# Moving the operand transposes for attention q/k, the mixer output and the second-norm input from TensorE to VectorE block transposes

A Trainium2 kernel in Tile, reviewed for correctness before it was run.

## The reference

~~~python
import math
import jax
import jax.numpy as jnp
from jax import lax
import numpy as np
D_MODEL = 2048
BATCH = 1
SEQ = 256
DEPTH = 1
A_HEADS = 4
A_QK_DIM = 256
A_V_DIM = 512
A_CONV = 4
CHUNK = 128
B_HEADS = 8
B_HEAD_DIM = 128
Q_BLOCK = 128
D_FF = 5632
FFN_CONV = 3
EPS = 1e-6
A_QK = A_HEADS * A_QK_DIM
A_V = A_HEADS * A_V_DIM
B_QK = B_HEADS * 2 * B_HEAD_DIM
B_V = B_HEADS * 2 * B_HEAD_DIM
SPLIT_SIZES = (2 * A_QK, A_V, A_V, 2 * A_HEADS, B_QK, B_QK, B_V, D_MODEL, D_MODEL)
P_IN = sum(SPLIT_SIZES)
kernel_name = 'hybrid_mlstm_diffattn_convffn'
def rmsnorm(x, g):
    xf = x.astype(jnp.float32)
    y = xf * lax.rsqrt(jnp.mean(xf * xf, axis=-1, keepdims=True) + EPS)
    return (y * g.astype(jnp.float32)).astype(x.dtype)
def causal_dwconv(x, w, b):
    k_w = w.shape[0]
    s = x.shape[1]
    xp = jnp.pad(x, ((0, 0), (k_w - 1, 0), (0, 0)))
    y = b + xp[:, 0:s, :] * w[0]
    for j in range(1, k_w):
        y = y + xp[:, j:j + s, :] * w[j]
    return y
def alibi_slopes(n):
    return jnp.asarray(2.0 ** (-8.0 * np.arange(1, n + 1) / n), dtype=jnp.float32)
def mlstm_chunkwise(q, k, v, i_pre, f_pre):
    bsz, nh, s, dk = q.shape
    dv = v.shape[-1]
    nc = s // CHUNK
    def to_chunks(a):
        a = a.reshape((bsz, nh, nc, CHUNK) + a.shape[3:])
        return jnp.moveaxis(a, 2, 0)
    logf = jax.nn.log_sigmoid(f_pre)
    logi = i_pre
    tril = jnp.tril(jnp.ones((CHUNK, CHUNK), dtype=bool))
    def step(carry, inp):
        c_st, n_st, m_st = carry
        qc, kc, vc, li, lf = inp
        b = jnp.cumsum(lf, axis=-1)
        dmat = jnp.where(tril, b[..., :, None] - b[..., None, :] + li[..., None, :], -jnp.inf)
        inter = b + m_st[..., None]
        m_t = jnp.maximum(jnp.max(dmat, axis=-1), inter)
        w_in = jnp.exp(dmat - m_t[..., None])
        g_inter = jnp.exp(inter - m_t)
        p = jnp.einsum('bhtd,bhsd->bhts', qc, kc) * w_in
        num = jnp.einsum('bhts,bhsv->bhtv', p, vc) + g_inter[..., None] * jnp.einsum('bhtd,bhdv->bhtv', qc, c_st)
        den = jnp.sum(p, axis=-1) + g_inter * jnp.einsum('bhtd,bhd->bht', qc, n_st)
        h = num / jnp.maximum(jnp.abs(den), jnp.exp(-m_t))[..., None]
        b_last = b[..., -1]
        ws = b_last[..., None] - b + li
        m_new = jnp.maximum(b_last + m_st, jnp.max(ws, axis=-1))
        decay = jnp.exp(b_last + m_st - m_new)
        ws = jnp.exp(ws - m_new[..., None])
        c_new = decay[..., None, None] * c_st + jnp.einsum('bhs,bhsd,bhsv->bhdv', ws, kc, vc)
        n_new = decay[..., None] * n_st + jnp.einsum('bhs,bhsd->bhd', ws, kc)
        return (c_new, n_new, m_new), h
    init = (jnp.zeros((bsz, nh, dk, dv), jnp.float32),
            jnp.zeros((bsz, nh, dk), jnp.float32),
            jnp.zeros((bsz, nh), jnp.float32))
    _, h = lax.scan(step, init, (to_chunks(q), to_chunks(k), to_chunks(v), to_chunks(logi), to_chunks(logf)))
    h = jnp.moveaxis(h, 0, 2)
    return h.reshape(bsz, nh, s, dv)
def diff_attention(q, k, v, lam, lam_init, subln_g):
    bsz, nh, s = q.shape[:3]
    nb = s // Q_BLOCK
    slopes = alibi_slopes(nh)[:, None, None, None]
    pos = jnp.arange(s)
    scale = B_HEAD_DIM ** -0.5
    qb = jnp.moveaxis(q.reshape(bsz, nh, nb, Q_BLOCK, 2, B_HEAD_DIM), 2, 0)
    def block(args):
        qblk, i = args
        t = i * Q_BLOCK + jnp.arange(Q_BLOCK)
        dist = t[:, None] - pos[None, :]
        logits = jnp.einsum('bhqcd,bhkcd->bhcqk', qblk, k) * scale - slopes * dist.astype(jnp.float32)
        logits = jnp.where(dist >= 0, logits, -jnp.inf)
        p = jax.nn.softmax(logits, axis=-1)
        a = p[:, :, 0] - lam * p[:, :, 1]
        return jnp.einsum('bhqk,bhkv->bhqv', a, v)
    o = lax.map(block, (qb, jnp.arange(nb)))
    o = rmsnorm(o, subln_g) * (1.0 - lam_init)
    o = jnp.transpose(o, (1, 0, 3, 2, 4))
    return o.reshape(bsz, s, nh * 2 * B_HEAD_DIM)
def setup_inputs(seed: int = 0) -> dict:
    key = jax.random.key(seed)
    ks = jax.random.split(key, 20)
    f32 = jnp.float32
    nrm = lambda kk, shape: jax.random.normal(kk, shape, dtype=f32)
    x = nrm(ks[0], (BATCH, SEQ, D_MODEL))
    norm1_g = 1.0 + 0.02 * nrm(ks[1], (DEPTH, D_MODEL))
    w_in = nrm(ks[2], (DEPTH, D_MODEL, P_IN)) * D_MODEL ** -0.5
    i_bias = 0.1 * nrm(ks[3], (DEPTH, A_HEADS))
    f_bias = jnp.linspace(3.0, 6.0, A_HEADS, dtype=f32)[None, :] + 0.1 * nrm(ks[4], (DEPTH, A_HEADS))
    if_bias = jnp.concatenate([i_bias, f_bias], axis=-1)
    qk_conv_w = nrm(ks[5], (DEPTH, A_CONV, 2 * A_QK)) * A_CONV ** -0.5
    qk_conv_b = 0.02 * nrm(ks[6], (DEPTH, 2 * A_QK))
    mlstm_norm_g = 1.0 + 0.02 * nrm(ks[7], (DEPTH, A_V))
    q_norm_g = 1.0 + 0.02 * nrm(ks[8], (DEPTH, B_HEAD_DIM))
    k_norm_g = 1.0 + 0.02 * nrm(ks[9], (DEPTH, B_HEAD_DIM))
    diff_lambda = 0.1 * nrm(ks[10], (DEPTH, 4, B_HEAD_DIM))
    subln_g = 1.0 + 0.02 * nrm(ks[11], (DEPTH, 2 * B_HEAD_DIM))
    w_out = nrm(ks[12], (DEPTH, D_MODEL, D_MODEL)) * D_MODEL ** -0.5
    norm2_g = 1.0 + 0.02 * nrm(ks[13], (DEPTH, D_MODEL))
    w_up = nrm(ks[14], (DEPTH, D_MODEL, 2 * D_FF)) * D_MODEL ** -0.5
    ffn_conv_w = nrm(ks[15], (DEPTH, FFN_CONV, 2 * D_FF)) * FFN_CONV ** -0.5
    ffn_conv_b = 0.02 * nrm(ks[16], (DEPTH, 2 * D_FF))
    w_down = nrm(ks[17], (DEPTH, D_FF, D_MODEL)) * D_FF ** -0.5
    return {'x': x, 'norm1_g': norm1_g, 'w_in': w_in, 'if_bias': if_bias,
            'qk_conv_w': qk_conv_w, 'qk_conv_b': qk_conv_b, 'mlstm_norm_g': mlstm_norm_g,
            'q_norm_g': q_norm_g, 'k_norm_g': k_norm_g, 'diff_lambda': diff_lambda,
            'subln_g': subln_g, 'w_out': w_out, 'norm2_g': norm2_g, 'w_up': w_up,
            'ffn_conv_w': ffn_conv_w, 'ffn_conv_b': ffn_conv_b, 'w_down': w_down}
def reference(x, norm1_g, w_in, if_bias, qk_conv_w, qk_conv_b, mlstm_norm_g, q_norm_g, k_norm_g,
              diff_lambda, subln_g, w_out, norm2_g, w_up, ffn_conv_w, ffn_conv_b, w_down):
    f32 = jnp.float32
    bsz, s, _ = x.shape
    split_idx = np.cumsum(SPLIT_SIZES)[:-1].tolist()
    for l in range(DEPTH):
        h = rmsnorm(x, norm1_g[l])
        proj = h @ w_in[l]
        a_qk, a_v, a_o, a_if, b_q, b_k, b_v, g_a, g_b = jnp.split(proj, split_idx, axis=-1)
        qk = jax.nn.silu(causal_dwconv(a_qk, qk_conv_w[l], qk_conv_b[l]))
        a_q, a_k = jnp.split(qk, 2, axis=-1)
        q_m = a_q.reshape(bsz, s, A_HEADS, A_QK_DIM).transpose(0, 2, 1, 3).astype(f32) * (A_QK_DIM ** -0.5)
        k_m = a_k.reshape(bsz, s, A_HEADS, A_QK_DIM).transpose(0, 2, 1, 3).astype(f32)
        v_m = a_v.reshape(bsz, s, A_HEADS, A_V_DIM).transpose(0, 2, 1, 3).astype(f32)
        gates = (a_if + if_bias[l]).astype(f32).reshape(bsz, s, 2, A_HEADS)
        i_pre = gates[:, :, 0].transpose(0, 2, 1)
        f_pre = gates[:, :, 1].transpose(0, 2, 1)
        h_m = mlstm_chunkwise(q_m, k_m, v_m, i_pre, f_pre)
        h_m = rmsnorm(h_m, mlstm_norm_g[l].reshape(A_HEADS, 1, A_V_DIM))
        h_m = h_m.transpose(0, 2, 1, 3).reshape(bsz, s, A_V)
        y_a = jax.nn.sigmoid(a_o) * h_m.astype(x.dtype)
        q_d = rmsnorm(b_q.reshape(bsz, s, B_HEADS, 2, B_HEAD_DIM).astype(f32), q_norm_g[l]).transpose(0, 2, 1, 3, 4)
        k_d = rmsnorm(b_k.reshape(bsz, s, B_HEADS, 2, B_HEAD_DIM).astype(f32), k_norm_g[l]).transpose(0, 2, 1, 3, 4)
        v_d = b_v.reshape(bsz, s, B_HEADS, 2 * B_HEAD_DIM).transpose(0, 2, 1, 3).astype(f32)
        lam_init = 0.8 - 0.6 * math.exp(-0.3 * l)
        lp = diff_lambda[l].astype(f32)
        lam = jnp.exp(jnp.sum(lp[0] * lp[1])) - jnp.exp(jnp.sum(lp[2] * lp[3])) + lam_init
        y_b = diff_attention(q_d, k_d, v_d, lam, lam_init, subln_g[l]).astype(x.dtype)
        y = jax.nn.sigmoid(g_a) * y_a + jax.nn.sigmoid(g_b) * y_b
        x = x + y @ w_out[l]
        h = rmsnorm(x, norm2_g[l])
        u = causal_dwconv(h @ w_up[l], ffn_conv_w[l], ffn_conv_b[l])
        u_g, u_v = jnp.split(u, 2, axis=-1)
        x = x + (jax.nn.silu(u_g) * u_v) @ w_down[l]
    return x
_drawn_inputs = setup_inputs
def setup_inputs(seed=0):
    import zlib
    import numpy as np
    out = dict(_drawn_inputs(seed))
    spreads = {}
    factors = {'norm1_g': 2.955,
     'qk_conv_b': 51.916,
     'mlstm_norm_g': 83.138,
     'q_norm_g': 5.984,
     'k_norm_g': 5.604,
     'subln_g': 63.884,
     'norm2_g': 12.2,
     'ffn_conv_b': 12.498}
    for name, (base, spread) in spreads.items():
        noise = np.random.default_rng([zlib.crc32(name.encode()), seed]).standard_normal(out[name].shape)
        drawn = base * np.exp(spread * noise) if base else spread * noise
        out[name] = jnp.asarray(drawn.astype(out[name].dtype))
    for name, factor in factors.items():
        out[name] = (out[name] * factor).astype(out[name].dtype)
    return out
~~~

## The kernel before

This version passed the check below.

~~~python
import math
from contextlib import ExitStack
import numpy as np
import concourse.bass as bass
import concourse.tile as tile
from concourse import mybir
from concourse._compat import with_exitstack
from concourse.masks import make_identity
F32 = mybir.dt.float32
F32R = mybir.dt.float32r
AF = mybir.ActivationFunctionType
ALU = mybir.AluOpType
AX = mybir.AxisListType
P = 128
S = 256
DM = 2048
KT = DM // P
DFF = 5632
NFT = DFF // P
EPS = 1e-6
AH, AQK, AV = 4, 256, 512
BH, BD = 8, 128
O_AV = 2 * AH * AQK
O_AO = O_AV + AH * AV
O_IF = O_AO + AH * AV
O_BQ = O_IF + 2 * AH
O_BK = O_BQ + BH * 2 * BD
O_BV = O_BK + BH * 2 * BD
O_GA = O_BV + BH * 2 * BD
O_GB = O_GA + DM
LAM_INIT = 0.8 - 0.6 * math.exp(0.0)
BIG = 1e30
AHEAD = 100
class Slots:
    def __init__(self):
        self.now = 0
        self.todo = {}
    def after(self, n, fn):
        self.todo.setdefault(self.now + n, []).append(fn)
    def tick(self):
        self.now += 1
        for fn in self.todo.pop(self.now, []):
            fn()
    def flush(self):
        while self.todo:
            self.tick()
@with_exitstack
def block_kernel(ctx: ExitStack, tc, x, xT, w_in, ifb, qkw, mg, qg, kg, dl, sg, w_out,
                 g1, g2, w_up, fw, w_down, out):
    nc = tc.nc
    ctx.enter_context(tc.manual_schedule(engines={mybir.EngineType.PE}))
    const = ctx.enter_context(tc.tile_pool(name="const", bufs=1))
    wp = ctx.enter_context(tc.tile_pool(name="wp", bufs=1))
    xp = ctx.enter_context(tc.tile_pool(name="xp", bufs=1))
    psum = ctx.enter_context(tc.tile_pool(name="psum", bufs=4, space=bass.MemoryType.PSUM))
    slots = Slots()
    def acc():
        return psum.tile([P, 512], F32, tag="acc", name="acc")
    def side():
        return psum.tile([P, 512], F32, tag="side", name="side")
    def load_chunk(dmas, ahead=AHEAD):
        with tc.high_priority(offset=ahead):
            raw = wp.tile([P, 2048], F32, tag="raw", name="raw", bufs=3)
            for view, src in dmas(raw):
                nc.sync.dma_start(view, src)
            parts = []
            for i in range(2):
                hi = wp.tile([P, 1024], F32R, tag="whi", name="whi", bufs=4)
                lo = wp.tile([P, 1024], F32R, tag="wlo", name="wlo", bufs=4)
                r = raw[:, i * 1024:(i + 1) * 1024]
                nc.scalar.copy(hi, r)
                nc.vector.tensor_tensor(lo, r, hi.bitcast(F32), ALU.subtract)
                parts += [(hi[:, n * 512:(n + 1) * 512], lo[:, n * 512:(n + 1) * 512]) for n in range(2)]
        return parts
    def col_chunk(w, c, col, ahead=AHEAD):
        def dmas(raw):
            yield (raw.rearrange("p (k n) -> p k n", n=512),
                   w[c * 512:(c + 1) * 512, col:col + 512].rearrange("(k p) n -> p k n", p=P))
        return load_chunk(dmas, ahead)
    def t_block(w, col, ah, al):
        ps = [acc(), acc()]
        for c in range(4):
            parts = col_chunk(w, c, col)
            for i in range(2):
                for k in (2 * i, 2 * i + 1):
                    whi, wlo = parts[k]
                    first, last = c == 0 and k == 0, c == 3 and k == 3
                    for t in range(2):
                        tok = slice(t * P, (t + 1) * P)
                        nc.tensor.matmul(ps[t], ah[c][:, k, tok], whi, start=first, stop=False)
                        nc.tensor.matmul(ps[t], ah[c][:, k, tok], wlo, start=False, stop=False)
                        nc.tensor.matmul(ps[t], al[c][:, k, tok], whi, start=False, stop=last)
                slots.tick()
        return ps
    def f_group(load, ah, al, ps=None, chunks=range(4)):
        ps = ps or [acc(), acc()]
        for c in chunks:
            parts = load(c)
            for i in range(2):
                for k in (2 * i, 2 * i + 1):
                    first, last = c == 0 and k == 0, c == 3 and k == 3
                    for f in range(4):
                        o = ps[f // 2][:, (f % 2) * S:(f % 2 + 1) * S]
                        whi, wlo = (t[:, f * P:(f + 1) * P] for t in parts[k])
                        st = first and f % 2 == 0
                        kw = dict(skip_group_check=True)
                        nc.tensor.matmul(o, whi, ah[c][:, k, :], start=st, stop=False, **kw)
                        nc.tensor.matmul(o, whi, al[c][:, k, :], start=False, stop=False, **kw)
                        nc.tensor.matmul(o, wlo, ah[c][:, k, :], start=False, stop=last, **kw)
                slots.tick()
        return ps
    def xtiles(c):
        both = xp.tile([P, 4, 2, S], F32R, tag=f"x{c}", name=f"x{c}")
        return both[:, :, 0], both[:, :, 1], both
    def split_scaled(hi, lo, src, scale):
        nc.scalar.activation(hi, src, AF.Copy, scale=scale)
        nc.vector.scalar_tensor_tensor(lo, src, scale, hi.bitcast(F32), ALU.mult, ALU.subtract)
    warm = const.tile([P, 1], F32, name="warm")
    nc.vector.memset(warm, 0.0)
    nc.scalar.copy(warm, warm)
    g1c = const.tile([P, KT], F32, name="g1c")
    nc.scalar.dma_start(g1c, g1)
    hh, hl = [], []
    p0 = ExitStack()
    start = p0.enter_context(tc.tile_pool(name="start", bufs=1))
    def first_load(c):
        hi, lo, _ = xtiles(c)
        hh.append(hi)
        hl.append(lo)
        def scaled(k, src):
            split_scaled(hi[:, k], lo[:, k], src, g1c[:, 4 * c + k:4 * c + k + 1])
        if c > 1:
            raw = start.tile([P, 4, S], F32, name=f"xr{c}")
            nc.sync.dma_start(raw, xT[c * 512:(c + 1) * 512].rearrange("(k p) n -> p k n", p=P))
            for k in range(4):
                scaled(k, raw[:, k])
            return col_chunk(w_in, c, 0, 0)
        parts = []
        for k in range(4):
            row = slice((4 * c + k) * P, (4 * c + k + 1) * P)
            wr = start.tile([P, 512], F32, name=f"wr{c}{k}")
            nc.sync.dma_start(wr, w_in[row, :512])
            xr = start.tile([P, S], F32, name=f"xr{c}{k}")
            nc.sync.dma_start(xr, xT[row])
            whi = start.tile([P, 512], F32R, name=f"wh{c}{k}")
            wlo = start.tile([P, 512], F32R, name=f"wl{c}{k}")
            nc.scalar.copy(whi, wr)
            scaled(k, xr)
            nc.vector.tensor_tensor(wlo, wr, whi.bitcast(F32), ALU.subtract)
            parts.append((whi, wlo))
        return parts
    ps0 = f_group(first_load, hh, hl)
    ident = const.tile([P, P], F32, name="ident")
    make_identity(nc, ident)
    ones = const.tile([P, P], F32, name="ones")
    nc.vector.memset(ones, 1.0)
    mhalf = const.tile([P, 16], F32, name="mhalf")
    nc.vector.memset(mhalf, -0.5)
    def load_const(name, shape, src):
        t = const.tile(shape, F32, name=name)
        nc.sync.dma_start(t, src)
        return t
    qkwc = load_const("qkwc", [P, KT, 5], qkw)
    fwc = load_const("fwc", [P, 2 * NFT, 4], fw)
    g2c = load_const("g2c", [P, KT], g2)
    qgc = load_const("qgc", [P, 1], qg)
    kgc = load_const("kgc", [P, 1], kg)
    ib = load_const("ib", [AH, 2], ifb)
    sgb = load_const("sgb", [P, 2 * BD], sg.partition_broadcast(P))
    nc.vector.tensor_scalar_mul(sgb, sgb, 1.0 - LAM_INIT)
    def rstd(out_, ss, n, count):
        nc.vector.tensor_scalar(out_, ss, 1.0 / count, EPS, ALU.mult, ALU.add)
        nc.gpsimd.tensor_tensor(out_, out_, mhalf[:, :n], ALU.pow)
    def row_norm(ssq, name):
        rs = const.tile([P, 2], F32, name=name)
        nc.vector.tensor_reduce(rs, ssq, AX.X, ALU.add)
        rstd(rs, rs, 2, DM)
        rsb = const.tile([P, S], F32, name="rsb")
        def spread():
            ps = side()
            for t in range(2):
                diag = const.tile([P, P], F32, name=f"diag{t}")
                nc.vector.tensor_scalar_mul(diag, ident, rs[:, t:t + 1])
                nc.tensor.matmul(ps[:, t * P:(t + 1) * P], ones, diag, start=True, stop=True)
            nc.vector.tensor_copy(rsb, ps[:, :S])
        return rs, rsb, spread
    sel = start.tile([AH, AH, P], F32, name="sel")
    nc.gpsimd.memset(sel, 0.0)
    nc.gpsimd.affine_select(sel, sel, pattern=[[-1, AH], [0, P]], compare_op=ALU.not_equal,
                            fill=1.0, base=0, channel_multiplier=1)
    cmask = start.tile([P, P], F32, name="cmask")
    nc.gpsimd.memset(cmask, 0.0)
    nc.gpsimd.affine_select(cmask, cmask, pattern=[[1, P]], compare_op=ALU.is_ge,
                            fill=BIG, base=0, channel_multiplier=-1)
    selr = const.tile([AH, AH, P], F32R, name="selr")
    nc.scalar.copy(selr, sel)
    cmr = const.tile([P, 2, P], F32R, name="cmr")
    nc.scalar.copy(cmr, cmask.unsqueeze(1).broadcast_to([P, 2, P]))
    identr = const.tile([P, P], F32R, name="identr")
    nc.scalar.copy(identr, ident)
    ifr = const.tile([P, KT, 36], F32, name="ifr")
    nc.gpsimd.memset(ifr, 0.0)
    for n in range(2):
        nc.sync.dma_start(ifr[:, :, 32 * n:32 * n + AH],
                          w_in[:, O_IF + n * AH:O_IF + (n + 1) * AH].rearrange("(k p) n -> p k n", p=P))
    xs = start.tile([P, 2, DM], F32, name="xs")
    ssx = const.tile([P, 2, 4], F32, name="ssx")
    ps2 = None
    for t in range(2):
        ps2 = f_group(lambda c: col_chunk(w_in, c, 2 * 512), hh, hl, ps2, [t])
        nc.sync.dma_start(xs[:, t], x[t * P:(t + 1) * P])
        for n in range(4):
            junk = start.tile([P, 512], F32, tag="junk", name="junk", bufs=2)
            nc.scalar.activation(junk, xs[:, t, n * 512:(n + 1) * 512], AF.Square,
                                 accum_out=ssx[:, t, n:n + 1])
    rs1, rsb1, spread1 = row_norm(ssx, "rs1")
    dlb = start.tile([P, 4, BD], F32, name="dlb")
    nc.sync.dma_start(dlb, dl.partition_broadcast(P))
    dpr = start.tile([P, 2, BD], F32, name="dpr")
    nc.vector.tensor_tensor(dpr[:, 0], dlb[:, 0], dlb[:, 1], ALU.mult)
    nc.vector.tensor_tensor(dpr[:, 1], dlb[:, 2], dlb[:, 3], ALU.mult)
    lsum = const.tile([P, 2], F32, name="lsum")
    nc.vector.tensor_reduce(lsum, dpr, AX.X, ALU.add)
    nc.scalar.activation(lsum, lsum, AF.Exp)
    nlam = const.tile([P, 1], F32, name="nlam")
    nc.vector.tensor_tensor(nlam, lsum[:, 1:2], lsum[:, 0:1], ALU.subtract)
    nc.vector.tensor_scalar_add(nlam, nlam, -LAM_INIT)
    p0.close()
    p1, p3 = ExitStack(), ExitStack()
    py = p3.enter_context(tc.tile_pool(name="py", bufs=1, side="right"))
    pa = p1.enter_context(tc.tile_pool(name="pa", bufs=1))
    dist = const.tile([P, S], F32, name="dist")
    nc.gpsimd.iota(dist, pattern=[[1, S]], base=-P, channel_multiplier=-1,
                   allow_small_or_imprecise_dtypes=True)
    nc.gpsimd.affine_select(dist, dist, pattern=[[-1, S]], compare_op=ALU.is_ge,
                            fill=-BIG, base=P, channel_multiplier=1)
    tus = [const.tile([P, 2, 3 + S], F32, name=f"tu{i}") for i in range(3)]
    for t in tus:
        nc.gpsimd.memset(t[:, :, 0:3], 0.0)
    n_tu = [0]
    def next_tu():
        n_tu[0] += 1
        return tus[n_tu[0] % 3]
    def conv(pool, src, rsb, w, ft, taps):
        tu = next_tu()
        nc.vector.tensor_tensor(tu[:, :, 3:], src, rsb.unsqueeze(1).broadcast_to([P, 2, S]), ALU.mult)
        cv = pool.tile([P, 2, S], F32, tag="cv", name="cv", bufs=4)
        for f in range(2):
            wf = w[:, ft[f]]
            nc.scalar.activation(cv[:, f], tu[:, f, 3:], AF.Identity,
                                 scale=wf[:, taps - 1:taps], bias=wf[:, taps:taps + 1])
            for d in range(1, taps):
                j = taps - 1 - d
                nc.vector.scalar_tensor_tensor(cv[:, f], tu[:, f, 3 - d:3 - d + S], wf[:, j:j + 1],
                                               cv[:, f], ALU.mult, ALU.add)
        return cv
    qk = {}
    def heads(g, ps):
        for b in range(2):
            ft = [4 * g + 2 * b, 4 * g + 2 * b + 1]
            cv = conv(pa, ps[b].rearrange("p (f s) -> p f s", f=2), rsb1, qkwc, ft, 4)
            o = pa.tile([P, 2, S], F32, tag=f"qk{g // 2}{b}", name="qk", bufs=1)
            nc.scalar.activation(o, cv, AF.Silu)
            qk[2 * g + b] = o
    def qk_group(g):
        heads(g, f_group(lambda c: col_chunk(w_in, c, g * 512), hh, hl))
    gate = {}
    def gates():
        ws = []
        for n, tag in enumerate(("qT", "kT")):
            w = pa.tile([P, KT // 2, 100], F32R, tag=tag, name="ifw")
            r = ifr[:, n * KT // 2:(n + 1) * KT // 2]
            nc.scalar.copy(w[:, :, :36], r)
            nc.vector.tensor_tensor(w[:, :, 64:], r, w[:, :, :36].bitcast(F32), ALU.subtract)
            nc.scalar.copy(w[:, :, 36:64], r[:, :, 4:32])
            ws.append(w)
        def rows():
            ps = side()
            for k in range(KT):
                a, b = hh[k // 4][:, k % 4], hl[k // 4][:, k % 4]
                w = ws[k // 8][:, k % 8]
                nc.tensor.matmul(ps[:100, :S], w, a, start=k == 0, stop=k == KT - 1, skip_group_check=True)
                nc.tensor.matmul(ps[:36, :S], w[:, :36], b, start=False, stop=k == KT - 1, skip_group_check=True)
            rows4 = pa.tile([AH, 4, S], F32, tag="qn", name="rows4")
            li, f, e, lf = (rows4[:, n] for n in range(4))
            for n, r in enumerate((li, f)):
                nc.scalar.copy(r, ps[64 + 32 * n:64 + 32 * n + AH, :S])
                nc.vector.tensor_tensor(r, ps[32 * n:32 * n + AH, :S], r, ALU.add)
                nc.vector.tensor_tensor(r, r, rsb1[:AH], ALU.mult)
                nc.vector.tensor_scalar_add(r, r, ib[:, n:n + 1])
            nc.scalar.activation(e, f, AF.Abs)
            nc.scalar.activation(e, e, AF.Exp, scale=-1.0)
            nc.scalar.activation(e, e, AF.Ln, bias=1.0)
            nc.vector.scalar_tensor_tensor(lf, f, 0.0, e, ALU.min, ALU.subtract)
            rows3 = pa.tile([AH, 2 * S + S + P], F32, tag="yb", name="rows3")
            b, nm, a = rows3[:, :S], rows3[:, S:2 * S], rows3[:, 2 * S:]
            mx = pa.tile([AH, S + P], F32, tag="gb", name="mx", bufs=1)
            for c in range(2):
                cs = slice(c * P, (c + 1) * P)
                nc.vector.tensor_tensor_scan(b[:, cs], ones[:AH, :], lf[:, cs], 0.0, ALU.mult, ALU.add)
            nc.vector.tensor_tensor(a[:, :S], li, b, ALU.subtract)
            nc.vector.tensor_scalar_add(a[:, S:], a[:, :P], b[:, P - 1:P])
            nc.vector.tensor_tensor_scan(mx[:, :P], a[:, :P], a[:, :P], 0.0, ALU.max, ALU.max)
            m1 = pa.tile([AH, 1], F32, name="m1")
            nc.vector.tensor_tensor(m1, b[:, P - 1:P], mx[:, P - 1:P], ALU.add)
            nc.vector.tensor_tensor_scan(mx[:, P:S], a[:, P:S], a[:, P:S], m1, ALU.max, ALU.max)
            nc.vector.scalar_tensor_tensor(nm, b, -1.0, mx[:, :S], ALU.mult, ALU.subtract)
            nc.vector.tensor_scalar_min(nm, nm, 88.0)
            nc.vector.tensor_copy(mx[:, S:], mx[:, P:S])
            mh = pa.tile([AH, S + P], F32R, name="mh")
            nc.scalar.copy(mh, mx)
            ml = pa.tile([AH, S + P], F32R, name="ml")
            nc.vector.tensor_tensor(ml, mx, mh.bitcast(F32), ALU.subtract)
            gate["mx"] = mh, ml
            def cols():
                pc = side()
                for n, src in enumerate((a[:, :P], a[:, P:S], a[:, S:], nm[:, :P], nm[:, P:])):
                    nc.tensor.transpose(pc[:, n * AH:(n + 1) * AH], src, ident[:AH, :AH])
                ac = pa.tile([P, 3, AH], F32, name="ac")
                em = pa.tile([P, 2, AH], F32, name="em")
                nc.vector.tensor_copy(ac, pc[:, :3 * AH].rearrange("p (n h) -> p n h", h=AH))
                nc.scalar.activation(em, pc[:, 3 * AH:5 * AH].rearrange("p (n h) -> p n h", h=AH), AF.Exp)
                gate["ac"], gate["em"] = ac, em
            slots.after(8, cols)
        slots.after(4, rows)
    def mlstm(j, v, hm):
        gb = pa.tile([P, AV], F32, tag="gb", name="gb", bufs=1)
        nc.gpsimd.dma_start(gb, mg[:, j * AV:(j + 1) * AV].partition_broadcast(P))
        q, k = qk[j], qk[AH + j]
        pm, pq = side(), side()
        kw = dict(skip_group_check=True)
        for n, mx in enumerate(gate["mx"]):
            nc.tensor.matmul(pm[:, :3 * P], selr[:, j], mx, start=n == 0, stop=False, **kw)
        nc.tensor.matmul(pm[:, :S], identr, cmr.rearrange("p n s -> p (n s)"), start=False, stop=True, **kw)
        first = pq.rearrange("p (n s) -> p n s", s=S)[:, :, :P]
        for d in range(2):
            nc.tensor.matmul(first, k[:, d, :P], q[:, d], start=d == 0, stop=False, **kw)
            nc.tensor.matmul(pq[:, P:S], k[:, d, P:], q[:, d, P:], start=False, stop=d == 1, **kw)
        w = pa.tile([P, 3 * P], F32, tag="wt", name="wt", bufs=1)
        ac = gate["ac"]
        for n in range(3):
            nc.scalar.activation(w[:, n * P:(n + 1) * P], pm[:, n * P:(n + 1) * P], AF.Exp,
                                 scale=-1.0, bias=ac[:, n, j:j + 1])
        pt = pa.tile([P, 3 * P], F32, tag="ptm", name="ptm", bufs=1)
        nc.vector.scalar_tensor_tensor(pt, pq[:, :3 * P], AQK ** -0.5, w, ALU.mult, ALU.mult)
        pth = pa.tile([P, 3 * P], F32R, tag="wt", name="pth", bufs=1)
        nc.scalar.copy(pth, pt)
        ptl = pa.tile([P, 3 * P], F32R, tag="sq", name="ptl", bufs=1)
        nc.vector.tensor_tensor(ptl, pt, pth.bitcast(F32), ALU.subtract)
        vh, vl = v
        def values(t):
            def go():
                pv, pd = side(), side()
                blocks = [(0, 0)] if t == 0 else [(2, 0), (1, 1)]
                for n, (blk, c) in enumerate(blocks):
                    hi, lo = (a[:, blk * P:(blk + 1) * P] for a in (pth, ptl))
                    f, l = n == 0, n == len(blocks) - 1
                    nc.tensor.matmul(pd[:, 0:1], pt[:, blk * P:(blk + 1) * P], ones[:, 0:1], start=f, stop=l)
                    nc.tensor.matmul(pv, hi, vh[:, c], start=f, stop=False)
                    nc.tensor.matmul(pv, hi, vl[:, c], start=False, stop=False)
                    nc.tensor.matmul(pv, lo, vh[:, c], start=False, stop=l)
                r = pa.tile([P, 4], F32, tag="mr", name="mr", bufs=2)
                nc.scalar.activation(r[:, 0:1], pd[:, 0:1], AF.Abs)
                nc.vector.tensor_tensor(r[:, 0:1], r[:, 0:1], gate["em"][:, t, j:j + 1], ALU.max)
                nc.vector.reciprocal(r[:, 1:2], r[:, 0:1])
                sq = py.tile([P, 512], F32, tag="yh3", name="sq", bufs=1)
                nc.scalar.activation(sq, pv, AF.Square, scale=r[:, 1:2], accum_out=r[:, 2:3])
                rstd(r[:, 3:4], r[:, 2:3], 1, AV)
                nc.vector.tensor_tensor(r[:, 3:4], r[:, 3:4], r[:, 1:2], ALU.mult)
                nc.vector.scalar_tensor_tensor(hm[:, t], pv, r[:, 3:4], gb, ALU.mult, ALU.mult)
            return go
        slots.after(2, values(0))
        slots.after(3, values(1))
    def qk_norm(ps, gain, dst, wait):
        st = pa.tile([P, 2, 4], F32, tag="st", name="st", bufs=2)
        for t in range(2):
            sq = pa.tile([P, 512], F32, tag="sq", name="sq", bufs=1)
            nc.scalar.activation(sq, ps[t], AF.Square, scale=rs1[:, t:t + 1])
            nc.vector.tensor_reduce(st[:, t], sq.rearrange("p (g d) -> p g d", d=BD), AX.X, ALU.add)
        rstd(st.rearrange("p t g -> p (t g)"), st.rearrange("p t g -> p (t g)"), 8, BD)
        qn = pa.tile([P, 2, 4, BD], F32, tag="qn", name="qn", bufs=1)
        for t in range(2):
            nc.vector.tensor_scalar_mul(st[:, t], st[:, t], rs1[:, t:t + 1])
            nc.vector.tensor_tensor(qn[:, t], ps[t].rearrange("p (g d) -> p g d", d=BD),
                                    st[:, t].unsqueeze(2).broadcast_to([P, 4, BD]), ALU.mult)
        def turn():
            for t in range(2):
                pt = side()
                for g in range(4):
                    nc.tensor.transpose(pt[:, g * P:(g + 1) * P], qn[:, t, g], ident)
                nc.scalar.activation(dst[:, :, t * P:(t + 1) * P],
                                     pt.rearrange("p (g s) -> p g s", s=P), AF.Copy, scale=gain[:, 0:1])
        slots.after(wait, turn)
    scale = BD ** -0.5
    def attention(h, hl_, t, qT, kT, v, yb):
        ns = (t + 1) * P
        slope = 2.0 ** (-8.0 * (h + 1) / BH)
        def logits():
            ps = side()
            sv = ps[:, :2 * ns].rearrange("p (c s) -> p c s", c=2)
            for c in range(2):
                g = 2 * hl_ + c
                nc.tensor.matmul(sv[:, c], qT[:, g, t * P:(t + 1) * P], kT[:, g, :ns], start=True, stop=True)
            lg = pa.tile([P, 2, ns], F32, tag="L", name="lg", bufs=1)
            nc.vector.scalar_tensor_tensor(lg, dist[:, S - ns:].unsqueeze(1).broadcast_to([P, 2, ns]),
                                           slope / scale, sv, ALU.mult, ALU.add)
            m = pa.tile([P, 6], F32, tag="am", name="am", bufs=3)
            nc.vector.tensor_reduce(m[:, 0:2], lg, AX.X, ALU.max)
            nc.vector.tensor_scalar_mul(m[:, 0:2], m[:, 0:2], -scale)
            pw = pa.tile([P, 2, ns], F32, tag="pw", name="pw", bufs=2)
            for c in range(2):
                nc.scalar.activation(pw[:, c], lg[:, c], AF.Exp, scale=scale, bias=m[:, c:c + 1],
                                     accum_out=m[:, 2 + c:3 + c])
            nc.vector.reciprocal(m[:, 4:6], m[:, 2:4])
            nc.vector.tensor_scalar_mul(m[:, 5:6], m[:, 5:6], nlam[:, 0:1])
            nc.vector.tensor_scalar_mul(pw[:, 0], pw[:, 0], m[:, 4:5])
            nc.vector.scalar_tensor_tensor(pw[:, 0], pw[:, 1], m[:, 5:6], pw[:, 0], ALU.mult, ALU.add)
            def turn():
                pt = side()
                for n in range(t + 1):
                    nc.tensor.transpose(pt[:, n * P:(n + 1) * P], pw[:, 0, n * P:(n + 1) * P], ident)
                at = [pa.tile([P, ns], F32R, tag=tag, name=tag, bufs=2) for tag in ("ath", "atl")]
                nc.scalar.copy(at[0], pt[:, :ns])
                nc.vector.tensor_tensor(at[1], pt[:, :ns], at[0].bitcast(F32), ALU.subtract)
                def values():
                    po = side()
                    for n in range(t + 1):
                        ah, al = (a[:, n * P:(n + 1) * P] for a in at)
                        vh, vl = (a[:, n, hl_ * 2 * BD:(hl_ + 1) * 2 * BD] for a in v)
                        nc.tensor.matmul(po[:, :2 * BD], ah, vh, start=n == 0, stop=False)
                        nc.tensor.matmul(po[:, :2 * BD], ah, vl, start=False, stop=False)
                        nc.tensor.matmul(po[:, :2 * BD], al, vh, start=False, stop=n == t)
                    r = pa.tile([P, 2], F32, tag="ar", name="ar", bufs=2)
                    sq = pa.tile([P, 512], F32, tag="sq", name="sq", bufs=1)
                    nc.scalar.activation(sq[:, :2 * BD], po[:, :2 * BD], AF.Square, accum_out=r[:, 0:1])
                    rstd(r[:, 1:2], r[:, 0:1], 1, 2 * BD)
                    nc.vector.scalar_tensor_tensor(yb[:, t, hl_ * 2 * BD:(hl_ + 1) * 2 * BD], po[:, :2 * BD],
                                                   r[:, 1:2], sgb, ALU.mult, ALU.mult)
                slots.after(2, values)
            slots.after(4, turn)
        return logits
    yh, yl = [], []
    def mixer(j):
        ps = t_block(w_in, O_AV + j * 512, hh, hl)
        v = (pa.tile([P, 2, 512], F32R, tag="v", name="vh"),
             pa.tile([P, 2, 512], F32R, tag="qn", name="vl"))
        for t in range(2):
            split_scaled(v[0][:, t], v[1][:, t], ps[t], rs1[:, t:t + 1])
        hm = pa.tile([P, 2, 512], F32, tag="hm", name="hm")
        slots.after(2, lambda: mlstm(j, v, hm))
        qT = pa.tile([P, 4, S], F32, tag="qT", name="qT")
        kT = pa.tile([P, 4, S], F32, tag="kT", name="kT")
        qk_norm(t_block(w_in, O_BQ + j * 512, hh, hl), qgc, qT, 4)
        qk_norm(t_block(w_in, O_BK + j * 512, hh, hl), kgc, kT, 4)
        ps = t_block(w_in, O_BV + j * 512, hh, hl)
        bv = (pa.tile([P, 2, 512], F32R, tag="bv", name="bvh"),
              py.tile([P, 2, 512], F32R, tag="yl3", name="bvl"))
        for t in range(2):
            split_scaled(bv[0][:, t], bv[1][:, t], ps[t], rs1[:, t:t + 1])
        yb = pa.tile([P, 2, 512], F32, tag="yb", name="yb")
        for n, (hl_, t) in enumerate([(0, 0), (0, 1), (1, 0), (1, 1)]):
            slots.after(1 + 3 * n, attention(2 * j + hl_, hl_, t, qT, kT, bv, yb))
        def gated(col, dst):
            ps = t_block(w_in, col + j * 512, hh, hl)
            for t in range(2):
                sgm = pa.tile([P, 512], F32, tag="sgm", name="sgm", bufs=2)
                nc.scalar.activation(sgm, ps[t], AF.Sigmoid, scale=rs1[:, t:t + 1])
                nc.vector.tensor_tensor(dst[:, t], dst[:, t], sgm, ALU.mult)
        gated(O_AO, hm)
        gated(O_GA, hm)
        gated(O_GB, yb)
        for t in range(2):
            nc.vector.tensor_tensor(hm[:, t], hm[:, t], yb[:, t], ALU.add)
        hi = py.tile([P, 4, S], F32R, name=f"yh{j}")
        lo = py.tile([P, 4, S], F32R, name=f"yl{j}")
        yh.append(hi)
        yl.append(lo)
        def turn():
            for n in range(2):
                pt = side()
                for m in range(2):
                    for t in range(2):
                        nc.tensor.transpose(pt[:, m * S + t * P:m * S + (t + 1) * P],
                                            hm[:, t, (2 * n + m) * P:(2 * n + m + 1) * P], ident)
                o = slice(2 * n, 2 * n + 2)
                pv = pt.rearrange("p (m s) -> p m s", s=S)
                nc.scalar.copy(hi[:, o], pv)
                nc.vector.tensor_tensor(lo[:, o], pv, hi[:, o].bitcast(F32), ALU.subtract)
        slots.after(4, turn)
    gates()
    slots.after(2, lambda: (spread1(), heads(0, ps0)))
    heads(2, f_group(lambda c: col_chunk(w_in, c, 2 * 512), hh, hl, ps2, [2, 3]))
    mixer(0)
    mixer(1)
    qk_group(1)
    qk_group(3)
    mixer(2)
    mixer(3)
    p2 = ExitStack()
    ss2 = const.tile([P, 2, 4], F32, name="ss2")
    z = []
    for n in range(4):
        ps = t_block(w_out, n * 512, yh, yl)
        if n == 0:
            p1.close()
            pb = p2.enter_context(tc.tile_pool(name="pb", bufs=1, reuse_waits="tile"))
            x2 = pb.tile([P, 2, DM], F32, name="x2")
            nc.scalar.dma_start(x2, x.rearrange("(t p) d -> p t d", p=P))
        cs = slice(n * 512, (n + 1) * 512)
        for t in range(2):
            nc.vector.tensor_tensor(x2[:, t, cs], ps[t], x2[:, t, cs], ALU.add)
            sq = pb.tile([P, 512], F32, tag="sq2", name="sq2", bufs=1)
            nc.scalar.activation(sq, x2[:, t, cs], AF.Square, accum_out=ss2[:, t, n:n + 1])
        hi, lo, both = xtiles(n)
        z.append(both)
        def turn(n=n, hi=hi, lo=lo):
            for b in range(2):
                pt = side()
                for m in range(2):
                    k = 4 * n + 2 * b + m
                    for t in range(2):
                        nc.tensor.transpose(pt[:, m * S + t * P:m * S + (t + 1) * P],
                                            x2[:, t, k * P:(k + 1) * P], ident)
                for m in range(2):
                    k = 4 * n + 2 * b + m
                    split_scaled(hi[:, 2 * b + m], lo[:, 2 * b + m], pt[:, m * S:(m + 1) * S],
                                 g2c[:, k:k + 1])
        slots.after(3, turn)
    p3.close()
    rs2, rsb2, spread2 = row_norm(ss2, "rs2")
    slots.after(7, spread2)
    def wide_group(w, col, bank):
        ps = [bank() for _ in range(4)]
        for c in range(4):
            parts = col_chunk(w, c, col)
            for i in range(2):
                for k in (2 * i, 2 * i + 1):
                    first, last = c == 0 and k == 0, c == 3 and k == 3
                    for f in range(4):
                        whi, wlo = (t[:, f * P:(f + 1) * P] for t in parts[k])
                        nc.tensor.matmul(ps[f], whi, z[c][:, k].rearrange("p t s -> p (t s)"),
                                         start=first, stop=last, skip_group_check=True)
                        nc.tensor.matmul(ps[f][:, :S], wlo, z[c][:, k, 0],
                                         start=False, stop=last, skip_group_check=True)
                slots.tick()
        return ps
    def ffn_conv(ps, ft):
        res = []
        for b in range(2):
            u = pc.tile([P, 2, S], F32, tag="u", name="u", bufs=3)
            for f in range(2):
                p = ps[2 * b + f]
                nc.scalar.copy(u[:, f], p[:, S:])
                nc.vector.tensor_tensor(u[:, f], p[:, :S], u[:, f], ALU.add)
            res.append(conv(pc, u, rsb2, fwc, [ft + 2 * b, ft + 2 * b + 1], 3))
        return res
    act = []
    for g in range(NFT // 4):
        ps = wide_group(w_up, g * 512, acc)
        if g == 0:
            pc = p2.enter_context(tc.tile_pool(name="pc", bufs=1))
        gs = ffn_conv(ps, 4 * g)
        for t in gs:
            nc.scalar.activation(t, t, AF.Silu)
        for t, v in zip(gs, ffn_conv(wide_group(w_up, DFF + g * 512, side), NFT + 4 * g)):
            a = pc.tile([P, 2, S], F32, name=f"act{len(act)}")
            nc.vector.tensor_tensor(a, t, v, ALU.mult)
            act.append(a)
    slots.flush()
    ps = [[acc() if n < 2 else side() for t in range(2)] for n in range(4)]
    for ks in [(0, 1)] + [(k,) for k in range(2, NFT - 2)] + [(NFT - 2, NFT - 1)]:
        parts = {}
        for k in ks:
            if k % 2 == 0:
                ah = pc.tile([P, 2, S], F32R, tag="ah", name="ah", bufs=2)
                al = pc.tile([P, 2, S], F32R, tag="al", name="al", bufs=2)
                nc.scalar.copy(ah, act[k // 2])
                nc.vector.tensor_tensor(al, act[k // 2], ah.bitcast(F32), ALU.subtract)
            parts[k] = ah, al, load_chunk(lambda raw: [(raw, w_down[k * P:(k + 1) * P, :])])
        for n in range(4):
            cs = slice(n * 512, (n + 1) * 512)
            for t in range(2):
                tok = slice(t * P, (t + 1) * P)
                for k in ks:
                    h_, l_ = (a[:, k % 2, tok] for a in parts[k][:2])
                    whi, wlo = parts[k][2][n]
                    nc.tensor.matmul(ps[n][t], h_, whi, start=k == 0, stop=False)
                    nc.tensor.matmul(ps[n][t], h_, wlo, start=False, stop=False)
                    nc.tensor.matmul(ps[n][t], l_, whi, start=False, stop=k == NFT - 1)
                if ks[-1] == NFT - 1:
                    nc.vector.tensor_tensor(x2[:, t, cs], ps[n][t], x2[:, t, cs], ALU.add)
                    nc.sync.dma_start(out[tok, cs], x2[:, t, cs])
    p2.close()
def kernel(x, norm1_g, w_in, if_bias, qk_conv_w, qk_conv_b, mlstm_norm_g, q_norm_g, k_norm_g,
           diff_lambda, subln_g, w_out, norm2_g, w_up, ffn_conv_w, ffn_conv_b, w_down):
    import concourse.bacc as bacc
    from concourse.bass_utils import run_bass_kernel_spmd
    def cols(a):
        a = np.asarray(a)
        a = a.reshape(a.shape[:-1] + (-1, P))
        return np.moveaxis(np.moveaxis(a, -1, 0), -1, 1)
    x0 = np.asarray(x)[0]
    arrays = {
        "x": x0,
        "xT": x0.T,
        "w_in": np.asarray(w_in)[0],
        "ifb": np.asarray(if_bias)[0].reshape(2, AH).T,
        "qkw": cols(np.concatenate([qk_conv_w[0], qk_conv_b], axis=0)),
        "mg": mlstm_norm_g,
        "qg": np.asarray(q_norm_g).T,
        "kg": np.asarray(k_norm_g).T,
        "dl": diff_lambda[0],
        "sg": subln_g,
        "w_out": np.asarray(w_out)[0],
        "g1": cols(norm1_g[0]),
        "g2": cols(norm2_g[0]),
        "w_up": np.asarray(w_up)[0],
        "fw": cols(np.concatenate([ffn_conv_w[0], ffn_conv_b], axis=0)),
        "w_down": np.asarray(w_down)[0],
    }
    arrays = {n: np.ascontiguousarray(a) for n, a in arrays.items()}
    nc = bacc.Bacc("TRN2", target_bir_lowering=False, num_devices=1)
    args = [nc.dram_tensor(n, a.shape, mybir.dt.from_np(a.dtype), kind="ExternalInput").ap()
            for n, a in arrays.items()]
    out = nc.dram_tensor("out", (S, DM), F32, kind="ExternalOutput").ap()
    with tile.TileContext(nc) as tc:
        block_kernel(tc, *args, out)
    r = run_bass_kernel_spmd(nc, [arrays], core_ids=[0])
    return r.results[0]["out"].reshape(1, S, DM)
~~~

## The change

The kernel spends TensorE time and `side` PSUM banks on fp32 transposes of the normed q/k, the mixer output `hm` and the residual `x2`. A helper, `block_turn`, does the same 128×128 transposes on VectorE as a 4×4 grid of 32×32 blocks, with all eight (token half, feature group) blocks of one grid position in one instruction. The results go from SBUF to SBUF, so the delayed `turn` closures disappear. The gain scaling and the hi/lo splits then read SBUF instead of PSUM.

~~~diff
--- before.py
+++ after.py
@@ -322,8 +322,14 @@
                 nc.scalar.activation(em, pc[:, 3 * AH:5 * AH].rearrange("p (n h) -> p n h", h=AH), AF.Exp)
                 gate["ac"], gate["em"] = ac, em
             slots.after(8, cols)
         slots.after(4, rows)
+    def block_turn(dst, src):
+        v = dst.rearrange("p m (t s) -> p t m s", t=2)
+        for a in range(4):
+            for b in range(4):
+                nc.vector.transpose(v[32 * b:32 * b + 32, :, :, 32 * a:32 * a + 32],
+                                    src[32 * a:32 * a + 32, :, :, 32 * b:32 * b + 32])
     def mlstm(j, v, hm):
         gb = pa.tile([P, AV], F32, tag="gb", name="gb", bufs=1)
         nc.gpsimd.dma_start(gb, mg[:, j * AV:(j + 1) * AV].partition_broadcast(P))
         q, k = qk[j], qk[AH + j]
@@ -370,9 +376,9 @@
                 nc.vector.scalar_tensor_tensor(hm[:, t], pv, r[:, 3:4], gb, ALU.mult, ALU.mult)
             return go
         slots.after(2, values(0))
         slots.after(3, values(1))
-    def qk_norm(ps, gain, dst, wait):
+    def qk_norm(ps, gain, dst):
         st = pa.tile([P, 2, 4], F32, tag="st", name="st", bufs=2)
         for t in range(2):
             sq = pa.tile([P, 512], F32, tag="sq", name="sq", bufs=1)
             nc.scalar.activation(sq, ps[t], AF.Square, scale=rs1[:, t:t + 1])
@@ -382,16 +388,10 @@
         for t in range(2):
             nc.vector.tensor_scalar_mul(st[:, t], st[:, t], rs1[:, t:t + 1])
             nc.vector.tensor_tensor(qn[:, t], ps[t].rearrange("p (g d) -> p g d", d=BD),
                                     st[:, t].unsqueeze(2).broadcast_to([P, 4, BD]), ALU.mult)
-        def turn():
-            for t in range(2):
-                pt = side()
-                for g in range(4):
-                    nc.tensor.transpose(pt[:, g * P:(g + 1) * P], qn[:, t, g], ident)
-                nc.scalar.activation(dst[:, :, t * P:(t + 1) * P],
-                                     pt.rearrange("p (g s) -> p g s", s=P), AF.Copy, scale=gain[:, 0:1])
-        slots.after(wait, turn)
+        block_turn(dst, qn)
+        nc.scalar.activation(dst, dst, AF.Copy, scale=gain[:, 0:1])
     scale = BD ** -0.5
     def attention(h, hl_, t, qT, kT, v, yb):
         ns = (t + 1) * P
         slope = 2.0 ** (-8.0 * (h + 1) / BH)
@@ -449,10 +449,10 @@
         hm = pa.tile([P, 2, 512], F32, tag="hm", name="hm")
         slots.after(2, lambda: mlstm(j, v, hm))
         qT = pa.tile([P, 4, S], F32, tag="qT", name="qT")
         kT = pa.tile([P, 4, S], F32, tag="kT", name="kT")
-        qk_norm(t_block(w_in, O_BQ + j * 512, hh, hl), qgc, qT, 4)
-        qk_norm(t_block(w_in, O_BK + j * 512, hh, hl), kgc, kT, 4)
+        qk_norm(t_block(w_in, O_BQ + j * 512, hh, hl), qgc, qT)
+        qk_norm(t_block(w_in, O_BK + j * 512, hh, hl), kgc, kT)
         ps = t_block(w_in, O_BV + j * 512, hh, hl)
         bv = (pa.tile([P, 2, 512], F32R, tag="bv", name="bvh"),
               py.tile([P, 2, 512], F32R, tag="yl3", name="bvl"))
         for t in range(2):
@@ -474,20 +474,12 @@
         hi = py.tile([P, 4, S], F32R, name=f"yh{j}")
         lo = py.tile([P, 4, S], F32R, name=f"yl{j}")
         yh.append(hi)
         yl.append(lo)
-        def turn():
-            for n in range(2):
-                pt = side()
-                for m in range(2):
-                    for t in range(2):
-                        nc.tensor.transpose(pt[:, m * S + t * P:m * S + (t + 1) * P],
-                                            hm[:, t, (2 * n + m) * P:(2 * n + m + 1) * P], ident)
-                o = slice(2 * n, 2 * n + 2)
-                pv = pt.rearrange("p (m s) -> p m s", s=S)
-                nc.scalar.copy(hi[:, o], pv)
-                nc.vector.tensor_tensor(lo[:, o], pv, hi[:, o].bitcast(F32), ALU.subtract)
-        slots.after(4, turn)
+        yt = pa.tile([P, 4, S], F32, tag="kT", name="yt")
+        block_turn(yt, hm.rearrange("p t (m f) -> p t m f", f=P))
+        nc.scalar.copy(hi, yt)
+        nc.vector.tensor_tensor(lo, yt, hi.bitcast(F32), ALU.subtract)
     gates()
     slots.after(2, lambda: (spread1(), heads(0, ps0)))
     heads(2, f_group(lambda c: col_chunk(w_in, c, 2 * 512), hh, hl, ps2, [2, 3]))
     mixer(0)
@@ -512,21 +504,12 @@
             sq = pb.tile([P, 512], F32, tag="sq2", name="sq2", bufs=1)
             nc.scalar.activation(sq, x2[:, t, cs], AF.Square, accum_out=ss2[:, t, n:n + 1])
         hi, lo, both = xtiles(n)
         z.append(both)
-        def turn(n=n, hi=hi, lo=lo):
-            for b in range(2):
-                pt = side()
-                for m in range(2):
-                    k = 4 * n + 2 * b + m
-                    for t in range(2):
-                        nc.tensor.transpose(pt[:, m * S + t * P:m * S + (t + 1) * P],
-                                            x2[:, t, k * P:(k + 1) * P], ident)
-                for m in range(2):
-                    k = 4 * n + 2 * b + m
-                    split_scaled(hi[:, 2 * b + m], lo[:, 2 * b + m], pt[:, m * S:(m + 1) * S],
-                                 g2c[:, k:k + 1])
-        slots.after(3, turn)
+        zt = pb.tile([P, 4, S], F32, tag="zt", name="zt", bufs=2)
+        block_turn(zt, x2[:, :, cs].rearrange("p t (m f) -> p t m f", f=P))
+        for m in range(4):
+            split_scaled(hi[:, m], lo[:, m], zt[:, m], g2c[:, 4 * n + m:4 * n + m + 1])
     p3.close()
     rs2, rsb2, spread2 = row_norm(ss2, "rs2")
     slots.after(7, spread2)
     def wide_group(w, col, bank):
~~~

## The check

The check is the build for the chip, then a run in the instruction-level simulator with its race detector on. The run must end, and the outputs must be finite and agree with the reference within bounds. The ways it can end:

A. it passes
B. a data race: two accesses to the same memory (SBUF, PSUM or DRAM) that nothing orders, a PSUM bank conflict among them
C. a semaphore race: a wait that different increments can meet, or an increment or clear that is not ordered with a wait and can change what the wait sees
D. deadlock or hang: instructions wait on each other for ever, whether the build finds the cycle, the simulator stops, or the run times out
E. NaN or inf turns up in an output or on the way
F. wrong values: finite, but they differ from the reference by more than the check allows
G. a read of memory that was never written or still holds another tile's data, or an access out of bounds
H. the build refuses the kernel: no space, an operand or instruction that the hardware rules do not allow, or a check of the builder such as low-precision accumulation
I. the chip stops the program with an error

## The review, before the run

**Index map.** The Trainium skill's page "VectorE: DVE Perf Modes" says the engine transposes only independent 32×32 blocks, so the grid positions must be swapped by hand.
- The helper does this: source `src[32 * a:32 * a + 32, :, :, 32 * b:32 * b + 32]` goes to `v[32 * b:32 * b + 32, :, :, 32 * a:32 * a + 32]`.
- `v` comes from `"p m (t s) -> p t m s"`, so both operands are [32, 2, 4, 32] and stream (t, m) in the same order. Each run of 32 elements is one block.
- The result is dst[f, m, 128t+s] = src[s, t, m, f], the layout the old `turn` functions produced.
- Sixteen calls of 32×256 elements cover all 128×1024 elements of `dst`, so nothing is left unwritten.

**Operand form.** Both sides are F32. Start partitions are 0, 32, 64 or 96, and each call has one tensor input, so the two-input quadrant hang does not arise. The destination has three free dims (steps 128, 256, 1) that do not merge. If the builder or the instruction took only two free dims, or the simulator blocked such a pattern differently, this would fail. This is the place that deserves the least trust.

**`qn` (one slot).** The order is `vl`, q's `qn`, k's `qn`.
- `vl` is last read by `values(1)`, 2+3 = 5 ticks into the 8-tick BQ block, before q's `qn` is written.
- q's `qn` is now read only by VectorE, before k's `qn` is written.

**`qT`, `kT`, `yt`.** `yt` borrows tag `kT`, with the same 4096 bytes.
- The logits read `kT` at ticks 1, 4, 7 and 10 after the BV block. The three `gated` blocks give 24 ticks, so every reader is traced before `yt` is written.
- `yt` is freed by the ScalarE copy and the VectorE subtract, before the next mixer's `kT`.
- The earlier `ifw` tiles in these tags are read by `rows` at tick 4, before mixer 0's AV block.

In these tags no wait points to a later instruction, and no instruction that first writes a tile reads the old one, so no slot cycle appears.

**`hm`, `yb`, `yh`/`yl`.** Attention values end at tick 1+9+4+2 = 16, before `gated(O_GB, yb)` finishes at 24. The `hm` add precedes `block_turn`. For j = 3, `yh3` and `yl3` reuse the slots of `sq` and `bvl`, whose readers are already traced.

**`p1.close()`.** It comes after the first `w_out` block. With the closures gone, every `hm` and `yt` access is already traced. `x2` and `zt` wait per tile through `reuse_waits="tile"`.

**`zt` and `xtiles`.** Each `zt` block reads `x2[:, :, cs]` after both token-half adds. The gain column 4n+m equals the old 4n+2b+m. The `x{n}` slots replace `hh`/`hl`, last read by mixer 3's final gate, earlier in TensorE order. Later `x2` updates are ordered after these reads by tile tracking.

**Space.** `pa` is unchanged.
- `pb` is 16384 + 2048 + 8192 = 26624 bytes, and `pc` is about 67584. Together they take 94208.
- The earlier phase held about 69632 in `pa` plus 32768 in `py`, or 102400, over the same base pools and fitted.
- Of these two, only `pb` stands beside `py` while it is open.

**PSUM.** `side` use drops, and `acc` is still freed by the same readers. `spread2` takes its `side` bank at tick 7 of the first wide group, as before.

**In-place scale.** `nc.scalar.activation(dst, dst, AF.Copy, scale=gain[:, 0:1])` reads and writes the same addresses. After the turn the partition is the feature, which matches `gain` [P, 1]. Its order after the 16 transposes is a tracked dependency on one tile.

**Numerics.** The transposes are fp32 moves. The hi/lo splits are the same arithmetic on the same values.

A 0.80, B 0.02, C 0.01, D 0.03, E 0.01, F 0.05, G 0.01, H 0.06, I 0.01

Forecast: A.

## The result

The version passed the check. It also gave the right result on a Trainium2 chip.

## An earlier try

An earlier version of this change was refused by the build:

~~~text
ValueError: Not enough space for pool "pa" with 72.40625 kb per partition, max_allocated=0 in MemoryType.SB. There was 68.8125 kb per partition left
  Pool allocated at kernel.py:231
  line 610, in kernel: block_kernel(tc, *args, out)
~~~

From that version to this one:

~~~diff
--- before.py
+++ after.py
@@ -475,7 +475,7 @@
         lo = py.tile([P, 4, S], F32R, name=f"yl{j}")
         yh.append(hi)
         yl.append(lo)
-        yt = pa.tile([P, 4, S], F32, tag="yt", name="yt")
+        yt = pa.tile([P, 4, S], F32, tag="kT", name="yt")
         block_turn(yt, hm.rearrange("p t (m f) -> p t m f", f=P))
         nc.scalar.copy(hi, yt)
         nc.vector.tensor_tensor(lo, yt, hi.bitcast(F32), ALU.subtract)
~~~

## Which parts matter

Each of these was run through the same check:

- the change without its part at lines 516 to 528 (from `def turn(n=n, hi=hi, lo=lo):`) of the kernel before: passed the check

## Why

**The space leaves no room for `yt` to have a tag of its own.** An earlier try gave `yt` its own tag and was refused: `pa` wanted 72.40625 kb with 68.8125 kb left. The tile is 4 × 256 × 4 bytes, or 4 kb per partition. The only edit since is `tag="kT"`, so `pa` now needs 68.40625 kb and has 0.40625 kb, or 416 bytes, to spare. Another full-size tag in `pa` would be refused again.

**Sharing `kT` is safe because its readers come first.** In one mixer trip `kT` is read by the four `logits` closures, at ticks 1, 4, 7 and 10 after the BV block. The three `gated` blocks then run 8 ticks each, 24 in all. The holder's last read at tick 10 thus stands before the first write of `yt` in code order. `yt` itself is last read by `nc.vector.tensor_tensor(lo, yt, hi.bitcast(F32), ALU.subtract)`, ahead of the next trip's `kT`. Borrowing tag `hm` instead would have made a cycle: `hm` is written earlier, its last reads are the transposes of `block_turn`, and the first of them would wait for that same slot (not run).

**The index map is right.** A 32×32 block transpose turns only the inside of a block, so the grid position must be swapped by the addresses. `v[32 * b:32 * b + 32, :, :, 32 * a:32 * a + 32]` against `src[32 * a:32 * a + 32, :, :, 32 * b:32 * b + 32]` does that. Both sides are [32, 2, 4, 32] and walk token half before feature group, because `v` is `"p m (t s) -> p t m s"`. Sixteen instructions of 32 × 256 elements fill 128 × 1024. Leaving `a` and `b` unswapped on the destination would put finite values in the wrong blocks. Naming `m` before `t` on one side would make the shapes [32, 4, 2, 32] and [32, 2, 4, 32], which would pair the wrong blocks if the build took them (neither was run).

**The gain sits on the right side of the turn.** `nc.scalar.activation(dst, dst, AF.Copy, scale=gain[:, 0:1])` follows `block_turn`, when the partition is the feature. Before the turn the partition is the token, and the same column would scale the wrong axis (not run). The scale touches the whole of `dst`, so it depends on all sixteen writes of one tile.

**`qn` keeps its order.** `vl` is last read by `values(1)`, 2 + 3 ticks into the 8-tick BQ block, before q's `qn` is written. The turn reads `qn` at once, so k's `qn` waits for VectorE reads that are already in the program.

**`hm` is complete before its turn.** Attention values end at tick 1 + 9 + 4 + 2 = 16 of 24, and the addition of `yb` precedes `block_turn`.

**The rest does not depend on the `x2` turn.** With the old TensorE closure kept for it, the kernel also passed. So the q/k and mixer turns do not need this part in order to pass. Its `zt` costs 8192 bytes in `pb`, where `pb` and `pc` together take 94208 bytes.

What the evidence does not settle is the numeric margin, any gain in time, and how each untried slip would have been reported. The q/k and mixer parts were not left out one at a time.

## On a chip

The result states that this version was also right on a Trainium2 chip, so whether the chip handles the partial-partition, three-free-dim block transposes as the simulator does was tested there. From one of the sixteen transposes to the next the output's start quadrant changes, and the input's changes every fourth time, but each has a single tensor input, and the hang that the Trainium skill's page "VectorE: DVE Perf Modes" describes on trn2 needs two SBUF tensor inputs in different quadrants. How often the chip run was repeated and how fast it was are not shown.

## The review in hindsight

The forecast was right. The step that decided it was the index map, worked out as dst[f, m, 128t+s] = src[s, t, m, f], together with the tick count that puts every reader of `kT` before `yt`.

The place it trusted least, the [32, 2, 4, 32] operands of the VectorE transpose, built and gave right values, so that doubt did not come true.

One real weakness is in the space paragraph. It says "`pa` is unchanged", which is true, but then puts `pa` at "about 69632" bytes and uses it, added to `py`, only as a yardstick for the later `pb` and `pc`. The refused try implies 70048 bytes with 416 to spare. The review treats `yt` in tag `kT` mainly as a question of ordering, and does not say that this tag is also what makes the pool fit.

## What to carry to other kernels

When a full-array transpose moves to VectorE, remember from the Trainium skill's page "VectorE: DVE Perf Modes" that only 32×32 blocks are transposed: check that the grid indices are swapped in the addresses, and that both operands walk their outer dims in the same order. A turn from SBUF to SBUF may need a staging tile where PSUM served before, as for `hm` and `x2` here, so count the pool to the byte; here one extra 4 kb tag was refused by the build. When the staging tile borrows another tile's tag, list that tile's deferred readers and count that the last one comes before the new first write, and check that the instruction which first writes the new tile does not itself read the old one.
